# A change to a kernel

A Trainium2 kernel in Tile. Each change is traced through the code before it is run; then its result is given, and at the end why.

## The reference

~~~python
import jax, jax.numpy as jnp
from jax import lax
import numpy as np
D_MODEL = 1024
BATCH = 1
SEQ = 2048
DEPTH = 1
DEC_BATCH = 8
DEC_SEQ = 16
PAST_LEN = 2048
CHUNK = 64
MIX_WIDTH = D_MODEL
M_WIDTH = MIX_WIDTH // 2
S_WIDTH = MIX_WIDTH - M_WIDTH
M_HEADS = 4
M_DK = M_WIDTH // M_HEADS
M_DV = M_DK
S_GROUPS = 4
CONV_W = 3
D_FF = 4 * D_MODEL
N_MOD = 6
EPS = 1e-6
OFF_Q = 0
OFF_K = OFF_Q + M_WIDTH
OFF_V = OFF_K + M_WIDTH
OFF_O = OFF_V + M_WIDTH
OFF_I = OFF_O + M_WIDTH
OFF_F = OFF_I + M_HEADS
OFF_B = OFF_F + M_HEADS
OFF_C = OFF_B + S_WIDTH
OFF_X = OFF_C + S_WIDTH
N_IN = OFF_X + S_WIDTH
kernel_name = "hybrid_mlstm_shortconv_streaming_step"
def _rms(x):
    x32 = x.astype(jnp.float32)
    return (x32 * lax.rsqrt(jnp.mean(jnp.square(x32), axis=-1, keepdims=True) + EPS)).astype(x.dtype)
def _group_rms(x, groups):
    shp = x.shape
    xg = x.reshape(shp[:-1] + (groups, shp[-1] // groups))
    return _rms(xg).reshape(shp)
def _mlstm_chunk(carry, inp):
    C0, n0, m0 = carry
    q, k, v, logi, logf = inp
    L = q.shape[2]
    b = jnp.cumsum(logf, axis=-1)
    a = logi - b
    m = b + jnp.maximum(m0[..., None], lax.cummax(a, axis=2))
    causal = jnp.tril(jnp.ones((L, L), dtype=bool))
    logw = (b - m)[..., :, None] + a[..., None, :]
    w = jnp.exp(jnp.where(causal, logw, -jnp.inf))
    g = jnp.exp(b + m0[..., None] - m)
    s = jnp.einsum('bhtd,bhsd->bhts', q, k) * w
    num = g[..., None] * jnp.einsum('bhtd,bhde->bhte', q, C0) + jnp.einsum('bhts,bhse->bhte', s, v)
    den = g * jnp.einsum('bhtd,bhd->bht', q, n0) + jnp.sum(s, axis=-1)
    h = num / jnp.maximum(jnp.abs(den), jnp.exp(-m))[..., None]
    mL = m[..., -1]
    wend = jnp.exp(b[..., -1:] - mL[..., None] + a)
    decay = jnp.exp(b[..., -1] + m0 - mL)
    C1 = decay[..., None, None] * C0 + jnp.einsum('bhs,bhsd,bhse->bhde', wend, k, v)
    n1 = decay[..., None] * n0 + jnp.einsum('bhs,bhsd->bhd', wend, k)
    return (C1, n1, mL), h
def _mlstm(q, k, v, logi, logf, C0, n0, m0):
    Bsz, T, H = q.shape[0], q.shape[1], q.shape[2]
    L = CHUNK if T % CHUNK == 0 else T
    NC = T // L
    f32 = jnp.float32
    def blocks(t):
        t = t.astype(f32).reshape((Bsz, NC, L, H) + t.shape[3:])
        return jnp.moveaxis(t, (1, 3), (0, 2))
    carry0 = (C0.astype(f32), n0.astype(f32), m0.astype(f32))
    carry, h = lax.scan(_mlstm_chunk, carry0, (blocks(q), blocks(k), blocks(v), blocks(logi), blocks(logf)))
    h = jnp.moveaxis(h, (0, 2), (1, 3)).reshape(Bsz, T, H, M_DV)
    return h, carry
def _layer(x, c, C0, n0, m0, conv_prev, w_ada, b_ada, g1, w_in, b_in, conv_w, g_mix, w_out, g2, w_up, w_down):
    Bsz, T, _ = x.shape
    mod = jax.nn.silu(c) @ w_ada + b_ada
    sh1, sc1, gt1, sh2, sc2, gt2 = jnp.split(mod[:, None, :], N_MOD, axis=-1)
    h = _rms(x) * g1 * (1 + sc1) + sh1
    z = h @ w_in + b_in
    q = z[..., OFF_Q:OFF_K].reshape(Bsz, T, M_HEADS, M_DK)
    k = z[..., OFF_K:OFF_V].reshape(Bsz, T, M_HEADS, M_DK) * (M_DK ** -0.5)
    v = z[..., OFF_V:OFF_O].reshape(Bsz, T, M_HEADS, M_DV)
    o_pre = z[..., OFF_O:OFF_I]
    logi = z[..., OFF_I:OFF_F].astype(jnp.float32)
    logf = jax.nn.log_sigmoid(z[..., OFF_F:OFF_B].astype(jnp.float32))
    hm, (C1, n1, m1) = _mlstm(q, k, v, logi, logf, C0, n0, m0)
    hm = _group_rms(hm.astype(x.dtype).reshape(Bsz, T, M_WIDTH), M_HEADS) * jax.nn.sigmoid(o_pre)
    bg = z[..., OFF_B:OFF_C]
    u = z[..., OFF_C:OFF_X] * z[..., OFF_X:N_IN]
    ext = jnp.concatenate([conv_prev.astype(u.dtype), u], axis=1)
    yc = conv_w[0] * ext[:, 0:T]
    for j in range(1, CONV_W):
        yc = yc + conv_w[j] * ext[:, j:j + T]
    ys = _group_rms(bg * yc, S_GROUPS)
    mix = jnp.concatenate([hm, ys], axis=-1) * g_mix
    x = x + gt1 * (mix @ w_out)
    h2 = _rms(x) * g2 * (1 + sc2) + sh2
    x = x + gt2 * (jnp.square(jax.nn.relu(h2 @ w_up)) @ w_down)
    return x, (C1, n1, m1, ext[:, -(CONV_W - 1):])
def setup_inputs(seed: int = 0) -> dict:
    key = jax.random.key(seed)
    ks = jax.random.split(key, 20)
    d = D_MODEL
    def nrm(k, shape, s):
        return s * jax.random.normal(k, shape, jnp.float32)
    b_in = nrm(ks[12], (DEPTH, N_IN), 0.02).at[:, OFF_F:OFF_B].add(jnp.linspace(3.0, 6.0, M_HEADS))
    return {
        "x_prompt": nrm(ks[0], (BATCH, SEQ, d), 1.0),
        "x_sample": nrm(ks[1], (DEC_BATCH, DEC_SEQ, d), 1.0),
        "c_prompt": nrm(ks[2], (BATCH, d), 1.0),
        "c_sample": nrm(ks[3], (DEC_BATCH, d), 1.0),
        "state_C": nrm(ks[4], (DEPTH, DEC_BATCH, M_HEADS, M_DK, M_DV), 0.1),
        "state_n": nrm(ks[5], (DEPTH, DEC_BATCH, M_HEADS, M_DK), 0.1),
        "state_m": nrm(ks[6], (DEPTH, DEC_BATCH, M_HEADS), 0.5),
        "state_conv": nrm(ks[7], (DEPTH, DEC_BATCH, CONV_W - 1, S_WIDTH), 1.0),
        "w_ada": nrm(ks[8], (DEPTH, d, N_MOD * d), 0.5 * d ** -0.5),
        "b_ada": nrm(ks[9], (DEPTH, N_MOD * d), 0.02),
        "g_norm1": 1.0 + nrm(ks[10], (DEPTH, d), 0.02),
        "w_in": nrm(ks[11], (DEPTH, d, N_IN), d ** -0.5),
        "b_in": b_in,
        "conv_w": nrm(ks[13], (DEPTH, CONV_W, S_WIDTH), CONV_W ** -0.5),
        "g_mix_out": 1.0 + nrm(ks[14], (DEPTH, MIX_WIDTH), 0.02),
        "w_out": nrm(ks[15], (DEPTH, MIX_WIDTH, d), MIX_WIDTH ** -0.5),
        "g_norm2": 1.0 + nrm(ks[16], (DEPTH, d), 0.02),
        "w_up": nrm(ks[17], (DEPTH, d, D_FF), d ** -0.5),
        "w_down": nrm(ks[18], (DEPTH, D_FF, d), D_FF ** -0.5),
        "g_final": 1.0 + nrm(ks[19], (d,), 0.02),
    }
def reference(x_prompt, x_sample, c_prompt, c_sample, state_C, state_n, state_m, state_conv,
              w_ada, b_ada, g_norm1, w_in, b_in, conv_w, g_mix_out, w_out, g_norm2, w_up, w_down, g_final):
    xp, xs = x_prompt, x_sample
    bp = xp.shape[0]
    C0p = jnp.zeros((bp, M_HEADS, M_DK, M_DV), jnp.float32)
    n0p = jnp.zeros((bp, M_HEADS, M_DK), jnp.float32)
    m0p = jnp.zeros((bp, M_HEADS), jnp.float32)
    cv0p = jnp.zeros((bp, CONV_W - 1, S_WIDTH), xp.dtype)
    pC, pn, pm, pcv, sC, sn, sm, scv = [], [], [], [], [], [], [], []
    for l in range(DEPTH):
        wl = (w_ada[l], b_ada[l], g_norm1[l], w_in[l], b_in[l], conv_w[l], g_mix_out[l],
              w_out[l], g_norm2[l], w_up[l], w_down[l])
        xp, (C1, n1, m1, cb) = _layer(xp, c_prompt, C0p, n0p, m0p, cv0p, *wl)
        pC.append(C1); pn.append(n1); pm.append(m1); pcv.append(cb)
        xs, (C2, n2, m2, cb2) = _layer(xs, c_sample, state_C[l], state_n[l], state_m[l], state_conv[l], *wl)
        sC.append(C2); sn.append(n2); sm.append(m2); scv.append(cb2)
    y_prompt = _rms(xp) * g_final
    y_sample = _rms(xs) * g_final
    return (y_prompt, y_sample,
            jnp.stack(pC), jnp.stack(pn), jnp.stack(pm), jnp.stack(pcv),
            jnp.stack(sC), jnp.stack(sn), jnp.stack(sm), jnp.stack(scv))
_drawn_inputs = setup_inputs
def setup_inputs(seed=0):
    import zlib
    import numpy as np
    out = dict(_drawn_inputs(seed))
    spreads = {}
    factors = {'g_mix_out': 21.699, 'g_norm2': 6.222, 'g_final': 7.906}
    for name, (base, spread) in spreads.items():
        noise = np.random.default_rng([zlib.crc32(name.encode()), seed]).standard_normal(out[name].shape)
        drawn = base * np.exp(spread * noise) if base else spread * noise
        out[name] = __import__('jax').numpy.asarray(drawn.astype(out[name].dtype))
    for name, factor in factors.items():
        out[name] = (out[name] * factor).astype(out[name].dtype)
    return out
~~~

## The kernel

This version passes the check below. Parts that the changes do not touch are left out, as marked.

~~~python
from contextlib import ExitStack, nullcontext
import numpy as np
import concourse.bass as bass
import concourse.tile as tile
from concourse import mybir
from concourse._compat import with_exitstack
F32 = mybir.dt.float32
F32R = mybir.dt.float32r
AF = mybir.ActivationFunctionType
ALU = mybir.AluOpType
ADD, SUB, MUL, MAX, MIN = ALU.add, ALU.subtract, ALU.mult, ALU.max, ALU.min
D = 1024
KT = 8
H = 4
NB = 8
TS = 16
EPS = 1e-6
# ... lines 18 to 29 stand in the diff
for _n, _w in (("bch", 24), ("convw", 12), ("g1", 8), ("g2", 8), ("gf", 8), ("gmix", 8),
               ("ident", 128), ("maskp", 128), ("masks", 128), ("bmask", 2)):
    PK[_n] = (_o, _o + _w)
    _o += _w
PKW = _o
@with_exitstack
def tile_hybrid(ctx: ExitStack, tc: tile.TileContext, xT, cst, early, rows_in, vgb, wada,
                wq, wk, wo, wvg, wbcx, wout, wup, wdown, cn_in, conv_in,
                yT, pcn_o, pm_o, pconv_o, scn_o, sm_o, sconv_o):
    nc = tc.nc
# ... lines 40 to 50 stand in the diff
    bada = erl[:, 72:120].rearrange("p (v k) -> p v k", v=6)
    ones = const.tile([128, 128], F32, name="ones")
    dve.memset(ones, 1.0)
    onesr = const.tile([128, 128], F32R, name="onesr")
    dve.tensor_copy(onesr, ones)
    modT = const.tile([128, 6, KT, 9], F32, name="modT")
    W = {}
    def wload(key, src, shape, eng):
        n = int(np.prod(shape))
        raw = wraw.tile([128, 1040], F32, name="wraw", tag="wraw")
        nc.sync.dma_start(raw[:, :n], src)
        hi = wsp.tile([128, 1040], F32R, name="whi", tag="whi")
        lo = wsp.tile([128, 1040], F32R, name="wlo", tag="wlo")
        act.activation(hi[:, :n], raw[:, :n], AF.Copy)
        ins = eng.tensor_tensor(lo[:, :n], raw[:, :n], hi[:, :n].bitcast(F32), SUB).ins
        W[key] = tuple(z[:, :n].rearrange("p (a b) -> p a b", a=shape[0]) for z in (hi, lo))
        return ins
    sched = []
    def load(key, src, shape, eng=dve):
        sched.append(("load", (key, src, shape, eng)))
    def run(fn, *args):
        sched.append(("run", (fn, args)))
    def emit(ahead):
        loads = [e[1] for e in sched if e[0] == "load"]
        done = 0
        def fetch(upto):
            nonlocal done
            while done < min(upto, len(loads)):
                key, src, shape, eng = loads[done]
# ... lines 80 to 96 left out
    def mm3(out, lh, rh, first, last):
        pe.matmul(out, lh[0], rh[0], start=first, stop=False)
        pe.matmul(out, lh[0], rh[1], start=False, stop=False)
        pe.matmul(out, lh[1], rh[0], start=False, stop=last)
    def newton(out, v, y0, t, z=None, first=True):
        if first:
            dve.tensor_tensor(t, y0, y0, MUL)
        dve.scalar_tensor_tensor(t, t, -0.5, v, MUL, MUL)
        dve.scalar_tensor_tensor(out, t, 1.5, y0 if z is None else z, ADD, MUL)
    epst = const.tile([128, 1], F32, name="epst")
    dve.memset(epst, EPS)
    def rstd_parts(ps, n, scale):
        v = nrm.tile([128, 384], F32, name="rv", tag="rv")[:, :n]
        y0 = nrm.tile([128, 384], F32, name="ry", tag="ry")[:, :n]
        t = nrm.tile([128, 384], F32, name="rt", tag="rt")[:, :n]
        act.activation(y0, ps, AF.Ln, scale=scale, bias=epst)
        dve.tensor_scalar(v, ps, scale, EPS, MUL, ADD)
        act.activation(y0, y0, AF.Exp, scale=-0.5)
        act.activation(t, y0, AF.Square)
        return v, y0, t
    def sq_split(sq, n):
        hi = nrm.tile([128, 384], F32R, name="sqhi", tag="rt")[:, :n]
        lo = nrm.tile([128, 384], F32R, name="sqlo", tag="rv")[:, :n]
        act.activation(hi, sq, AF.Copy)
        dve.tensor_tensor(lo, sq, hi.bitcast(F32), SUB)
        return hi, lo
    def colsum(hl, n):
        ps = psm.tile([128, 512], F32, name="rms", tag="at")[:, :n]
        pe.matmul(ps, onesr, hl[0], start=True, stop=False)
        pe.matmul(ps, onesr, hl[1], start=False, stop=True)
        return ps
    def sq_add(acc, xk, first, n, eng=pool):
        if first:
            act.activation(acc, xk, AF.Square)
        else:
# ... lines 132 to 139 stand in the diff
    def rms_from(acc, n, out, split=False):
        if split:
            ps = colsum(sq_split(acc, n), n)
        else:
            ps = psm.tile([128, 512], F32, name="rms", tag="at")[:, :n]
            pe.matmul(ps, ones, acc, start=True, stop=True)
        v, y0, t = rstd_parts(ps, n, 1.0 / D)
        newton(out, v, y0, t, first=False)
    def rtile(n):
        return nrm.tile([128, 384], F32, name="rbca", tag="rbca")[:, :n]
    def modulate(xt, r, c0, c1, npr, vA, vB, hi, lo, on_act=False):
        n = c1 - c0
        np_ = min(c1, npr) - c0
        for k in range(KT):
            t = nrm.tile([128, 384], F32, name="mt", tag="mt", bufs=2)[:, :n]
            pool.tensor_tensor(t, xt[:, k, c0:c1], r[:, c0:c1], MUL)
            if np_ > 0 and on_act:
                act.activation(t[:, :np_], t[:, :np_], AF.Identity, scale=modT[:, vA, k, 0:1], bias=modT[:, vB, k, 0:1])
            elif np_ > 0:
                dve.tensor_scalar(t[:, :np_], t[:, :np_], modT[:, vA, k, 0:1], modT[:, vB, k, 0:1], MUL, ADD)
            if np_ < n:
                t3 = t[:, max(np_, 0):n].rearrange("p (b s) -> p b s", b=NB)
                dve.tensor_tensor(t3, t3, modT[:, vA, k, 1:9].unsqueeze(2).to_broadcast([128, NB, TS]), MUL)
                dve.tensor_tensor(t3, t3, modT[:, vB, k, 1:9].unsqueeze(2).to_broadcast([128, NB, TS]), ADD)
            act.activation(hi[:, k, c0:c1], t, AF.Copy)
            dve.tensor_tensor(lo[:, k, c0:c1], t, hi[:, k, c0:c1].bitcast(F32), SUB)
    def gated_add(ps, x, n, npr, v, c):
        if npr:
            dve.scalar_tensor_tensor(x[:, c, :npr], ps[:, :npr], modT[:, v, c, 0:1], x[:, c, :npr], MUL, ADD)
        if npr < n:
            t = nrm.tile([128, 128], F32, name="gat", tag="gat")
            t3 = t.rearrange("p (b s) -> p b s", b=NB)
# ... lines 172 to 178 stand in the diff
    x1s = [dram.tile([128, KT * n], F32, name=f"x1s{i}") for i, (_, n, _) in enumerate(BLOCKS)]
    x1r = [dram.tile([128, n], F32, name=f"x1r{i}") for i, (_, n, _) in enumerate(BLOCKS)]
    def seg(t0, n):
        return slice(KT * t0, KT * (t0 + n))
    def load_x(i):
        t0, n, _ = BLOCKS[i]
        x = pl.tile([128, XW], F32, name="x", tag="x", bufs=2)
        xfull[i] = x
        (nc.gpsimd if i == 0 else nc.sync).dma_start(x[:, :KT * n], xT[:, seg(t0, n)])
        return x[:, :KT * n].rearrange("p (k t) -> p k t", k=KT)
# ... lines 189 to 194 left out
    act.activation(sg, cT, AF.Exp, scale=-1.0)
# ... lines 196 to 205 left out
    g1, g2, gf, gmix = C("g1"), C("g2"), C("gf"), C("gmix")
    adaps = {}
    def ada_load(grp, s, raw=None):
        if raw is None:
            raw = pa.tile([128, 1032], F32, name="araw", tag=("araw", "cs0", "cs1")[s % 3])[:, :1024]
        nc.sync.dma_start(raw, wada[grp * 16 + s])
        W["ada", grp, s] = raw
    def ada_step(grp, s):
# ... lines 214 to 216 left out
        raw = W["ada", grp, s]
# ... lines 218 to 220 left out
    def ada_end(grp, half):
        sb = nrm.tile([128, 256], F32, name="adas", tag="mt", bufs=2)
# ... lines 223 to 230 left out
        for v2 in range(2):
            v = grp * 2 + v2
            src = pt[:, :, 64 * v2:64 * v2 + 64].rearrange("p b (j x) -> p j b x", j=2)[:, :, :, 0:9]
# ... lines 234 to 252 left out
    hcur = {}
# ... lines 254 to 260 left out
    def mod1(i, cuts):
        t0, n, smp = BLOCKS[i]
        npr = n - 128 if smp else n
        hi = pa.tile([128, KT, 384], F32R, name="hhi", tag="hhi")
        lo = pa.tile([128, KT, 384], F32R, name="hlo", tag="hlo")
        hcur[i] = (hi, lo)
        for c0, c1 in zip(cuts, cuts[1:]):
            modulate(xs[i], hcur["r", i], c0, c1, npr, 1, 0, hi, lo, i == 2)
    def mmtile(n):
        return psm.tile([128, 512], F32, name="mm", tag="mm", bufs=NMM)[:, :n]
    def proj(h, key, n, ps=None, k0=0, k1=KT, order=tuple(range(KT))):
        w = W[key]
        if ps is None:
            ps = mmtile(n)
        for j in range(k0, k1):
            k = order[j]
            mm3(ps, (w[0][:, k], w[1][:, k]), (h[0][:, k, :n], h[1][:, k, :n]), j == 0, j == KT - 1)
        return ps
    def plan_block(i):
        t0, n, smp = BLOCKS[i]
        nt = n // 128
        npr = n - 128 if smp else n
        last = i + 1 == len(BLOCKS)
# ... lines 284 to 434 left out
        def hd_s(c):
            Y = Z["hd", c]
# ... lines 437 to 445 left out
            kw = pa.tile([128, H, 128], F32, name="kw", tag="kw")
# ... lines 447 to 467 left out
        def hd_num_(c, heads):
            Y = Z["hd", c]
# ... lines 470 to 498 left out
        def hd_norm_(c):
            Y = Z["hd", c]
# ... lines 501 to 514 left out
        def hd_upd(c, heads, q=0):
            Y = Z["hd", c]
            kw, gb = Y["kw"], Y["gb"]
# ... lines 518 to 543 left out
        def hd_out(c):
            Y = Z["hd", c]
# ... lines 546 to 557 left out
        def cc(g):
# ... lines 559 to 568 left out
            if smp:
                us = pa.tile([128, NB, TS + 2], F32, name="us", tag="us")
# ... lines 571 to 582 left out
        def cb_(g):
# ... lines 584 to 586 left out
            sq = nrm.tile([128, 384], F32, name="csq", tag="sq", bufs=2)[:, :n]
# ... lines 588 to 595 left out
        def cend_(g):
            yb = Z["yb"]
            p2 = colsum(Z["csq"], n)
            v, y0, t = rstd_parts(p2, n, 1.0 / 128)
# ... lines 600 to 604 left out
        def mod1_after():
            with tc.issue_after(Z["last"][0]), tc.issue_after(Z["last"][1]):
                mod1(i + 1, [0, BLOCKS[i + 1][1]])
        def stats1_after():
            with tc.issue_after(Z["am"]):
                stats1(i + 1)
        def outp(c, k0, k1):
            ps = proj((Z["mhi"], Z["mlo"]), ("w", i, c), n, Z.get(("o", c)), k0, k1,
                      (4, 5, 0, 1, 2, 3, 6, 7))
            Z["o", c] = ps
            if k1 == KT:
                gated_add(ps, Z["x"], n, npr, 2, c)
# ... lines 617 to 623 stand in the diff
        run(begin)
        pos = 0
        def unit(fn, *a):
            nonlocal pos
            run(fn, *a)
            for f, aa in sides.get(pos, []):
                if f is ada_step:
                    load(None, aa, None)
                run(f, *aa)
# ... lines 633 to 687 left out
        if i == 0:
            run(warm)
            order = [0, 8, 1, 9, 2, 10, 11, 3, 12, 13, 14, 15, None, 4, 5]
# ... lines 691 to 707 left out
        for ch in "k0 q0 k1 q1 o0 k2 q2 k3 q3 o1 o2 o3".split():
            wt, fn = dict(k=(wk, kproj), q=(wq, qproj), o=(wo, oproj))[ch[0]]
# ... lines 710 to 725 left out
        if not last:
            run(mod1_after)
        for c in range(3, KT):
            load(("w", i, c), wout[c], (KT, 128), pool if c % 3 == 2 else dve)
            run(outp, c, 0, 8)
            if late:
                run(*late.pop(0))
        run(fin)
    def stats2_end(i):
        t0, n, _ = BLOCKS[i]
# ... lines 736 to 868 stand in the diff
        z = pl_.tile([128, w], F32, name=nm, tag=nm, bufs=2 if nm == "x" else 1)
        spots += [z[:, j * 1024:j * 1024 + 1024] for j in range(c_)]
    spots.append(pa.tile([128, 2, H, 128], F32, name="bc", tag="bc", bufs=2).rearrange("p a b c -> p (a b c)"))
    for s in range(8):
        ada_load(0, s, spots[s])
    w0lo = None
    for half in range(2):
        ins = wload(("vg", 0, half, 0), wvg[half * 2], (4, 260), dve if half else pool)
        w0lo = w0lo or ins
# ... lines 878 to 895 left out
    def first_mod_(half):
        ada_end(0, half)
        if half == 0:
            hcur[0] = tuple(pa.tile([128, KT, 384], F32R, name=nm, tag=nm) for nm in ("hhi", "hlo"))
        hi, lo = hcur[0]
        ks = slice(4 * half, 4 * half + 4)
        for c0 in (0, 128, 256):
            cs_ = slice(c0, c0 + 128)
# ... lines 904 to 906 left out
            dve.tensor_tensor(lo[:, ks, cs_], xh[:, ks, cs_], hi[:, ks, cs_].bitcast(F32), SUB)
        if half == 0:
            with tc.issue_after(w0lo):
                for k in range(4, KT):
                    pool.tensor_tensor(xh[:, k], xs[0][:, k], hcur["r", 0], MUL)
    def warm():
        z = psm.tile([128, 512], F32, name="warm", tag="at")
        for _ in range(10):
            pe.matmul(z[:, :128], ones, ones, start=True, stop=True)
# ... lines 916 to 931 stand in the diff
    f = {k: np.asarray(v) for k, v in inp.items()}
    dt = f["x_prompt"].dtype
    xp = f["x_prompt"].reshape(NTOK, D)
    x = np.concatenate([xp[:SPLIT], f["x_sample"].reshape(NB * TS, D), xp[SPLIT:]], 0)
    xT = np.concatenate([x[t0:t0 + n].reshape(n, KT, 128).transpose(2, 1, 0).reshape(128, KT * n)
                         for t0, n, _ in BLOCKS], 1)
    c = np.concatenate([f["c_prompt"], f["c_sample"]], 0)
    cT = c.reshape(9, KT, 128).transpose(2, 1, 0).reshape(128, 72)
    early = np.concatenate([cT, f["b_ada"][0].reshape(48, 128).T], 1)
# ... lines 941 to 943 left out
    def tiles(m):
        return m.reshape(KT, 128, -1, 128).transpose(2, 1, 0, 3).reshape(-1, 128, 1024)
    wq, wk, wo = tiles(w[:, 0:512]), tiles(w[:, 512:1024]), tiles(w[:, 1536:2048])
    bcx = np.stack([tiles(w[:, o:o + 512]) for o in (2056, 2568, 3080)], 1).reshape(12, 128, 1024)
    halves = []
    vgb = []
    for hf in range(2):
        vs = slice(1024 + 256 * hf, 1280 + 256 * hf)
        gs = slice(2048 + 4 * hf, 2052 + 4 * hf)
        m = np.concatenate([w[:, vs], w[:, gs]], 1)
        halves.append(m.reshape(2, 4, 128, 260).transpose(0, 2, 1, 3).reshape(2, 128, 1040))
        vgb += [b[vs], b[gs]]
# ... lines 956 to 963 stand in the diff
    maskp = np.where(t[None, :] >= t[:, None], 0.0, -1e30)
    masks = np.where((t[None, :] >= t[:, None]) & (t[None, :] // TS == t[:, None] // TS), 0.0, -1e30)
    bmask = (t[:, None] // TS % 2 == np.arange(2)[None, :]) * 1.0
    def pm8(v):
        return v.reshape(KT, 128).T
    cst = np.concatenate([bch, convw, pm8(f["g_norm1"][0]), pm8(f["g_norm2"][0]), pm8(f["g_final"]),
                          pm8(f["g_mix_out"][0]), np.eye(128).astype(dt), maskp.astype(dt), masks.astype(dt),
                          bmask.astype(dt)], 1)
    rmask = np.concatenate([np.arange(384) % 128 != 0, np.arange(128) % TS != 0]).astype(dt)
    rows = np.concatenate([np.broadcast_to(rmask, (4, 512)), f["state_m"][0].T], 1)
    cn = np.concatenate([f["state_C"][0], f["state_n"][0][..., None]], -1).transpose(2, 1, 0, 3)
    conv = f["state_conv"][0].reshape(NB, 2, 4, 128).transpose(3, 2, 0, 1)
    arrs = dict(xT=xT, cst=cst, early=early, rows_in=rows, vgb=vgb, wada=wada, wq=wq, wk=wk, wo=wo, wvg=wvg,
                wbcx=bcx, wout=wout, wup=wup, wdown=wdown, cn_in=cn, conv_in=conv)
# ... lines 978 to 984 stand in the diff
    sconv = r["sconv"].transpose(2, 3, 1, 0).reshape(1, NB, 2, 512)
    ns = NB * TS
    yp = np.concatenate([y[:SPLIT], y[SPLIT + ns:]], 0)
    outs = (yp[None], y[SPLIT:SPLIT + ns].reshape(NB, TS, D), pcn[None, None, :, :, :128], pcn[None, None, :, :, 128],
            r["pm"].reshape(1, 1, H), pconv, scn[None, ..., :128], scn[None, ..., 128],
            r["sm"].T[None], sconv)
    return tuple(np.ascontiguousarray(o) for o in outs)
def kernel(**inputs):
    import concourse.bacc as _bacc
# ... lines 994 to 998 left out
    args = [nc.dram_tensor(k, a.shape, _mybir.dt.from_np(a.dtype), kind="ExternalInput").ap()
            for k, a in arrays.items()]
    args += [nc.dram_tensor(k, s, F32, kind="ExternalOutput").ap() for k, s in _OUTS]
# ... lines 1002 to 1005 left out
~~~

## The check

Each version is built for the chip and then run in the instruction-level simulator with its race detector on. The run must end, and the outputs must be finite and agree with the reference within bounds. A version can fail by a data race, a semaphore race, a deadlock, NaN or inf, wrong values, a read of memory that it has not written, or a refusal by the build. The simulator fills memory that was never written with NaN and refuses most reads of bytes that still belong to an earlier tile. Tile gives a tile its slot at its first write; tiles of one tag take their slots in the order in which the code first writes them, while other ready work may be reordered; a deadlock over slots is found when the kernel is built. The race detector takes semaphore waits and drains, with what follows from them, as order. Queue order serves between TensorE's matmuls and transposes, except in the row-tile case below; on another engine it does not order a compute instruction's write after an earlier compute instruction's read, whatever the distance. It also counts as data races, when nothing orders them, two engines on one PSUM bank and 32-partition quadrant, reads included; two matmuls from different row tiles of one tiling mode into one bank and quadrant; and two Pool instructions in which different Q7 cores both read or both write the same 16 partitions, the cores being counted from each operand's start partition. A wait on an engine's compute instruction covers its earlier compute instructions. Most reads of SBUF or PSUM bytes last written under another tensor's name are refused, padding included.

## Change 1, to the kernel above

~~~diff
--- before.py
+++ after.py
@@ -18,12 +18,14 @@
 NTOK = 2048
 BLOCKS = [(0, 384, False), (384, 256, True), (640, 384, False), (1024, 384, False),
           (1408, 384, False), (1792, 384, False)]
-PARTS = [(2, 3), (4, 5), (0, 1)]
+HALVES = [(0, 364), (364, 364), (728, 364), (1092, 364), (1456, 360), (1816, 360)]
+HN = 364
 SPLIT = 512
 TOTAL = 2176
 PSUM = bass.MemoryType.PSUM
 DRAM = bass.MemoryType.DRAM
 NMM = 3
+QUAD = ((0, 0), (0, 1), (1, 1), (1, 0))
 NAT = 5
 PK = {}
 _o = 0
@@ -40,11 +42,13 @@
     act, dve, pool, pe = nc.scalar, nc.vector, nc.gpsimd, nc.tensor
     nc.scalar.preload_act_table_set('natural_log_exp_and_others')
     const = ctx.enter_context(tc.tile_pool(name="const", bufs=1))
-    wraw = ctx.enter_context(tc.tile_pool(name="wraw", bufs=4))
-    wsp = ctx.enter_context(tc.tile_pool(name="wsp", bufs=3))
-    nrm = ctx.enter_context(tc.tile_pool(name="nrm", bufs=1))
-    psm = ctx.enter_context(tc.tile_pool(name="psm", bufs=NAT, space=PSUM))
     dram = ctx.enter_context(tc.tile_pool(name="dram", bufs=1, space=DRAM))
+    acc5 = const.tile([128, 384], F32, name="acc5")
+    pA = ctx.enter_context(ExitStack())
+    wraw = pA.enter_context(tc.tile_pool(name="wraw", bufs=4))
+    wsp = pA.enter_context(tc.tile_pool(name="wsp", bufs=3))
+    nrm = pA.enter_context(tc.tile_pool(name="nrm", bufs=1))
+    psm = pA.enter_context(tc.tile_pool(name="psm", bufs=NAT, space=PSUM))
     erl = const.tile([128, 120], F32, name="erl")
     nc.sync.dma_start(erl, early)
     cT = erl[:, 0:72].rearrange("p (k r) -> p k r", k=KT)
@@ -132,8 +136,8 @@
             sq = nrm.tile([128, 384], F32, name="sq", tag="sq", bufs=2)[:, :n]
             act.activation(sq, xk, AF.Square)
             eng.tensor_tensor(acc, acc, sq, ADD)
-    def sumsq(xt, n, eng=pool):
-        acc = nrm.tile([128, 384], F32, name="sacc", tag="sacc")[:, :n]
+    def sumsq(xt, n, eng=pool, keep=False):
+        acc = acc5[:, :n] if keep else nrm.tile([128, 384], F32, name="sacc", tag="sacc")[:, :n]
         for k in range(KT):
             sq_add(acc, xt[:, k, :n], k == 0, n, eng)
         return acc
@@ -172,7 +176,6 @@
             dve.tensor_tensor(t3, ps[:, npr:n].rearrange("p (b s) -> p b s", b=NB),
                               modT[:, v, c, 1:9].unsqueeze(2).to_broadcast([128, NB, TS]), MUL)
             dve.tensor_tensor(x[:, c, npr:n], x[:, c, npr:n], t, ADD)
-    pA = ctx.enter_context(ExitStack())
     pl = pA.enter_context(tc.tile_pool(name="pl", bufs=1))
     pa = pA.enter_context(tc.tile_pool(name="pa", bufs=1))
     ctx.enter_context(tc.manual_schedule(engines={mybir.EngineType.PE}))
@@ -617,7 +620,7 @@
         def fin():
             x = Z["x"]
             nc.gpsimd.dma_start(x1s[i], x.rearrange("p k t -> p (k t)"))
-            hcur["acc2", i] = sumsq(x, n)
+            hcur["acc2", i] = sumsq(x, n, keep=last)
         sides = {}
         def at(pos, fn, *a):
             sides.setdefault(pos, []).append((fn, a))
@@ -736,133 +739,322 @@
         r = rtile(n)
         rms_from(hcur["acc2", i], n, r)
         nc.sync.dma_start(x1r[i], r)
+    def stats_last():
+        i = len(BLOCKS) - 1
+        n = BLOCKS[i][1]
+        nb, ps_ = B["nb"], B["ps"]
+        ps = ps_.tile([128, 512], F32, name="st", tag="st")[:, :n]
+        pe.matmul(ps, ones, acc5[:, :n], start=True, stop=True)
+        v = nb.tile([128, 384], F32, name="bv", tag="bv")[:, :n]
+        y0 = nb.tile([128, 384], F32, name="by", tag="by")[:, :n]
+        t = nb.tile([128, 384], F32, name="bt", tag="bt")[:, :n]
+        r = nb.tile([128, 384], F32, name="br", tag="br")[:, :n]
+        rstd_into(ps, v, y0, t, r)
+        nc.sync.dma_start(x1r[i], r)
+    def rstd_into(ps, v, y0, t, r):
+        act.activation(y0, ps, AF.Ln, scale=1.0 / D, bias=epst)
+        dve.tensor_scalar(v, ps, 1.0 / D, EPS, MUL, ADD)
+        act.activation(y0, y0, AF.Exp, scale=-0.5)
+        act.activation(t, y0, AF.Square)
+        newton(r, v, y0, t, first=False)
     B = {}
-    def open_b():
+    NP = len(HALVES) // 2
+    us = [[dram.tile([128, 2, 7 * HALVES[2 * p][1]], F32, name=f"us{p}_{g}") for g in range(8)] for p in range(NP)]
+    def pieces(t0, n):
+        for i, (b0, bn, _) in enumerate(BLOCKS):
+            lo, hi = max(t0, b0), min(t0 + n, b0 + bn)
+            if lo < hi:
+                yield i, lo - b0, hi - lo, lo - t0
+    def segments(t0, n):
+        cuts = sorted({t0, t0 + n, *(c for c in (SPLIT, SPLIT + NB * TS) if t0 < c < t0 + n)})
+        return [(a - t0, b - t0, SPLIT <= a < SPLIT + NB * TS) for a, b in zip(cuts, cuts[1:])]
+    def split_w(key, src, lo_eng):
+        hi = B["wl"].tile([128, 512], F32R, name="whi", tag="whi")
+        lo = B["wl"].tile([128, 512], F32R, name="wlo", tag="wlo")
+        act.activation(hi, src, AF.Copy)
+        lo_eng.tensor_tensor(lo, src, hi.bitcast(F32), SUB)
+        W[key] = tuple(z.rearrange("p (a b) -> p a b", a=4) for z in (hi, lo))
+    def fetch_w(u, src):
+        raw = []
+        for h in range(2):
+            t = B["wr"].tile([128, 1024], F32, name="wraw", tag="wraw", bufs=4)
+            nc.sync.dma_start(t, src[:, h * 1024:h * 1024 + 1024])
+            raw.append(t)
+        W["raw", u] = raw
+    ORDER = (1, 6, 5, 7, 2, 4, 3)
+    def prep_w(u, q):
+        r0, r1 = W["raw", u]
+        a11, a12, a22, a21 = r0[:, 0:512], r0[:, 512:1024], r1[:, 0:512], r1[:, 512:1024]
+        def comb(i, x, y, op):
+            t = B["wr"].tile([128, 512], F32, name=f"ws{i}", tag=f"ws{i}")
+            dve.tensor_tensor(t, x, y, op)
+            W["s", u, i] = t
+            return t
+        i = ORDER[q]
+        if i == 1:
+            src = a11
+        elif i == 6:
+            src = comb(2, comb(1, a21, a22, ADD), a11, SUB)
+        elif i == 5:
+            src = W["s", u, 1]
+        elif i == 7:
+            src = comb(3, a11, a21, SUB)
+        elif i == 2:
+            src = a12
+        elif i == 4:
+            src = a22
+        else:
+            src = comb(4, a12, W["s", u, 2], SUB)
+        split_w((u, i), src, pool)
+    def mm12(out, w, x, first):
+        seq = [(w[k][a], x[k][b]) for k in range(len(w)) for a, b in ((0, 0), (0, 1), (1, 0))]
+        for z, (lh, rh) in enumerate(seq):
+            pe.matmul(out, lh, rh, start=first and z == 0, stop=z == len(seq) - 1, skip_group_check=not first)
+    def open_up():
         pA.close()
-        B["l"] = ctx.enter_context(tc.tile_pool(name="pbl", bufs=1, reuse_waits="tile"))
-        B["l"].tile([128, 16], F32, name="pad")
-        B["p"] = ctx.enter_context(tc.tile_pool(name="pbe", bufs=1, reuse_waits="tile"))
-    def plan_part(part):
-        ch = [(t0, n, n - 128 if smp else n) for t0, n, smp in (BLOCKS[j] for j in PARTS[part])]
-        lastp = part == 2
-        def pre(part=part, ch=ch):
-            pool_ = B["l"] if part % 2 else B["p"]
-            for ci, (t0, n, npr) in enumerate(ch):
-                a = pool_.tile([128, KT * 384], F32, name=f"acc{ci}{part % 2}", tag=f"acc{ci}{part % 2}")
-                nc.sync.dma_start(a[:, :KT * n], x1s[PARTS[part][ci]])
-                r = nrm.tile([128, 384], F32, name="r2", tag="rv" if ci == 0 else "rbca")
-                nc.sync.dma_start(r[:, :n], x1r[PARTS[part][ci]])
-                B["acc", part, ci] = a[:, :KT * n].rearrange("p (k t) -> p k t", k=KT)
-                B["r", part, ci] = r[:, :n]
-        def mod2(part=part, ch=ch):
-            for ci, (t0, n, npr) in enumerate(ch):
-                hi = B["p"].tile([128, KT, 384], F32R, name=f"h2hi{ci}", tag=f"h2hi{ci}")
-                lo = B["p"].tile([128, KT, 384], F32R, name=f"h2lo{ci}", tag=f"h2lo{ci}")
-                modulate(B["acc", part, ci], B["r", part, ci], 0, n, npr, 4, 3, hi, lo)
-                B["h", part, ci] = (hi, lo)
-        def up_tiles(p):
-            pool_ = B["l"] if p % 2 else B["p"]
-            for ci in range(2):
-                B["u", ci, p % 2] = tuple(pool_.tile([128, 4, 384], F32R, name=f"u{z}{ci}{p % 2}",
-                                                     tag=f"u{z}{ci}{p % 2}") for z in ("hi", "lo"))
-        def up(p, f, ci):
-            n = ch[ci][1]
-            us = B["u", ci, p % 2]
-            ps = proj(B["h", part, ci], ("up", part, p, f), n)
-            rl = nrm.tile([128, 384], F32, name="sq", tag="sq", bufs=2)[:, :n]
-            act.activation(rl, ps, AF.Relu)
-            pool.tensor_tensor(rl, rl, rl, MUL)
-            act.activation(us[0][:, f, :n], rl, AF.Copy)
-            dve.tensor_tensor(us[1][:, f, :n], rl, us[0][:, f, :n].bitcast(F32), SUB)
-        def down(p, cp, c2, ci, key):
-            t0, n, npr = ch[ci]
-            us, w = B["u", ci, p % 2], W[key]
-            c = cp * 2 + c2
-            cs_ = slice(c2 * 128, c2 * 128 + 128)
-            ps = psm.tile([128, 512], F32, name="dn", tag="at")[:, :n]
-            for k in range(4):
-                mm3(ps, (w[0][:, k, cs_], w[1][:, k, cs_]), (us[0][:, k, :n], us[1][:, k, :n]), k == 0, k == 3)
-            tail = lastp and ci == 1
-            with tc.high_priority() if lastp and p == 7 else nullcontext():
-                gated_add(ps, B["acc", part, ci], n, npr, 5, c)
-                if p == 7:
-                    if c == 0:
-                        B["sa", ci] = nrm.tile([128, 384], F32, name="sacc", tag="mt" if ci else "sacc", bufs=1 + ci)[:, :n]
-                    if tail and c == 7:
-                        B["sb"] = nrm.tile([128, 384], F32, name="sq", tag="sq", bufs=2)[:, :n]
-                        act.activation(B["sb"], B["acc", part, ci][:, c], AF.Square)
+        up = B["up"] = ctx.enter_context(ExitStack())
+        def p(name, **kw):
+            return up.enter_context(tc.tile_pool(name=name, reuse_waits="tile", **kw))
+        B["ct"] = p("bct", bufs=2)
+        B["nb"] = p("bnb", bufs=1)
+        B["h"] = p("bh", bufs=1)
+        B["stg"] = p("bstg", bufs=1)
+        B["wr"] = p("bwr", bufs=1)
+        B["wl"] = p("bwl", bufs=9)
+        B["ps"] = p("bps", bufs=1, space=PSUM)
+    def stage_load(p):
+        n = HALVES[2 * p][1]
+        st = B["stg"].tile([128, 5, 4, HN], F32, name="stg", tag="stg")
+        r = B["stg"].tile([128, 2, HN], F32, name="rst", tag="rst")
+        B["st"] = st
+        for c in range(2):
+            t0, _ = HALVES[2 * p + c]
+            for i, off, ln, at in pieces(t0, n):
+                src = x1s[i].rearrange("p (k t) -> p k t", k=KT)
+                for kh in range(2):
+                    nc.sync.dma_start(st[:, c + 2 * kh, :, at:at + ln], src[:, 4 * kh:4 * kh + 4, off:off + ln])
+                nc.sync.dma_start(r[:, c, at:at + ln], x1r[i][:, off:off + ln])
+        B["r"] = r
+    def stage_mod(p, c, kh):
+        t0, n = HALVES[2 * p + c]
+        x = B["st"][:, c + 2 * kh, :, :n]
+        pool.tensor_tensor(x, x, B["r"][:, c, :n].unsqueeze(1).to_broadcast([128, 4, n]), MUL)
+        for k in range(4):
+            kk = 4 * kh + k
+            for a, b, smp in segments(t0, n):
+                z = x[:, k, a:b]
+                if smp:
+                    z3 = z.rearrange("p (b s) -> p b s", b=NB)
+                    dve.tensor_tensor(z3, z3, modT[:, 4, kk, 1:9].unsqueeze(2).to_broadcast([128, NB, TS]), MUL)
+                    dve.tensor_tensor(z3, z3, modT[:, 3, kk, 1:9].unsqueeze(2).to_broadcast([128, NB, TS]), ADD)
+                else:
+                    act.activation(z, z, AF.Identity, scale=modT[:, 4, kk, 0:1], bias=modT[:, 3, kk, 0:1])
+    def stage_split(p, q):
+        n = HALVES[2 * p][1]
+        st = B["st"]
+        b11, b12, b21, b22, t2 = (st[:, j, :, :n] for j in range(5))
+        i = ORDER[q]
+        if i == 1:
+            src = b11
+        elif i == 6:
+            dve.tensor_tensor(b12, b12, b11, SUB)
+            dve.tensor_tensor(t2, b22, b12, SUB)
+            src = t2
+        elif i == 5:
+            src = b12
+        elif i == 7:
+            dve.tensor_tensor(b11, t2, b11, SUB)
+            src = b11
+        elif i == 2:
+            src = b21
+        elif i == 4:
+            dve.tensor_tensor(b21, b21, t2, SUB)
+            src = b21
+        else:
+            src = b22
+        hi = B["h"].tile([128, 4, HN], F32R, name=f"h{i}hi", tag=f"h{i}hi")[:, :, :n]
+        lo = B["h"].tile([128, 4, HN], F32R, name=f"h{i}lo", tag=f"h{i}lo")[:, :, :n]
+        act.activation(hi, src, AF.Copy)
+        (pool if q in (2, 5) else dve).tensor_tensor(lo, src, hi.bitcast(F32), SUB)
+        B["hc", i] = (hi, lo)
+    def up_unit(p, j, between):
+        n = HALVES[2 * p][1]
+        u = ("u", p, j)
+        ct = B["ct"].tile([128, 7, n], F32, name="ct", tag="ct")
+        banks = [B["ps"].tile([128, 512], F32, name=f"bk{z}", tag=f"bk{z}", bufs=2)[:, :n] for z in range(3)]
+        where = {1: 0, 2: 0, 6: 1, 7: 1, 4: 1, 5: 2, 3: 2}
+        begun = {1, 6, 5}
+        c11, c12, c21, c22 = (ct[:, z] for z in (0, 1, 2, 3))
+        for q, i in enumerate(ORDER):
+            w, h = W[u, i], B["hc", i]
+            bk = banks[where[i]]
+            mm12(bk, [(w[0][:, k], w[1][:, k]) for k in range(4)], [(h[0][:, k], h[1][:, k]) for k in range(4)],
+                 i in begun)
+            if i == 1:
+                act.activation(c21, bk, AF.Copy)
+            elif i == 6:
+                dve.tensor_tensor(c12, c21, bk, ADD)
+            elif i == 7:
+                dve.tensor_tensor(c22, c21, bk, ADD)
+                dve.tensor_tensor(c22, c22, banks[2], ADD)
+            elif i == 2:
+                act.activation(c11, bk, AF.Relu)
+            elif i == 4:
+                dve.tensor_tensor(c21, c21, bk, ADD)
+            elif i == 3:
+                dve.tensor_tensor(c12, c12, bk, ADD)
+            between(q)
+        act.activation(ct[:, 1:4], ct[:, 1:4], AF.Relu)
+        act.activation(ct[:, 0:4], ct[:, 0:4], AF.Square)
+        dve.tensor_tensor(c12, c12, c11, SUB)
+        dve.tensor_tensor(ct[:, 4], c22, c12, SUB)
+        dve.tensor_tensor(ct[:, 5:7], ct[:, 4:5].to_broadcast([128, 2, n]), ct[:, 0:3:2], SUB)
+        nc.sync.dma_start(us[p][j // 2][:, j % 2], ct.rearrange("p a b -> p (a b)"))
+    SLOT = {1: 0, 2: 2, 3: 3, 5: 1, 6: 4, 7: 5, 4: 6}
+    def open_down():
+        B["up"].close()
+        def p(name, **kw):
+            return ctx.enter_context(tc.tile_pool(name=name, reuse_waits="tile", **kw))
+        B["acc"] = p("dacc", bufs=1)
+        B["y"] = p("dy", bufs=1)
+        B["nb"] = p("dnb", bufs=1)
+        B["uc"] = p("duc", bufs=1)
+        B["wr"] = p("dwr", bufs=1)
+        B["wl"] = p("dwl", bufs=8)
+        B["ps"] = p("dps", bufs=1, space=PSUM)
+    def u_load(p, g, q):
+        n = HALVES[2 * p][1]
+        i = ORDER[q]
+        raw = B["uc"].tile([128, 2, HN], F32, name="ur", tag="ur", bufs=5)[:, :, :n]
+        nc.sync.dma_start(raw, us[p][g][:, :, SLOT[i] * n:SLOT[i] * n + n])
+        hi = B["uc"].tile([128, 2, HN], F32R, name="uhi", tag="uhi", bufs=9)[:, :, :n]
+        lo = B["uc"].tile([128, 2, HN], F32R, name="ulo", tag="ulo", bufs=9)[:, :, :n]
+        act.activation(hi, raw, AF.Copy)
+        dve.tensor_tensor(lo, raw, hi.bitcast(F32), SUB)
+        B["uh", p, g, i] = (hi, lo)
+    def down_half(p, g, cd, between):
+        n = HALVES[2 * p][1]
+        u = ("d", p, g, cd)
+        for q, i in enumerate(ORDER):
+            w, x = W[u, i], B["uh", p, g, i]
+            ps = B["ps"].tile([128, 2, 512], F32, name="dn", tag="dn", bufs=3)[:, :, :n]
+            for c2 in range(2):
+                mm12(ps[:, c2], [(w[0][:, 2 * c2 + k], w[1][:, 2 * c2 + k]) for k in range(2)],
+                     [(x[0][:, k], x[1][:, k]) for k in range(2)], True)
+            if g == 0:
+                B["a", p, i, cd] = B["acc"].tile([128, 2, HN], F32, name=f"a{i}{cd}", tag=f"a{i}{cd}")[:, :, :n]
+                act.activation(B["a", p, i, cd], ps, AF.Copy)
+            else:
+                a = B["a", p, i, cd]
+                dve.tensor_tensor(a, a, ps, ADD)
+            between(q)
+    def y_load(p):
+        n = HALVES[2 * p][1]
+        y = B["y"].tile([128, 2, KT, n], F32, name="y", tag="y")
+        B["yt"] = y
+        for c in range(2):
+            t0, _ = HALVES[2 * p + c]
+            for i, off, ln, at in pieces(t0, n):
+                src = x1s[i].rearrange("p (k t) -> p k t", k=KT)
+                nc.sync.dma_start(y[:, c, :, at:at + ln], src[:, :, off:off + ln])
+    def combine(p, cd):
+        a = {i: B["a", p, i, cd] for i in ORDER}
+        n = HALVES[2 * p][1]
+        dve.tensor_tensor(a[6], a[6], a[1], ADD)
+        dve.tensor_tensor(a[1], a[1], a[2], ADD)
+        dve.tensor_tensor(a[7], a[7], a[6], ADD)
+        dve.tensor_tensor(a[6], a[6], a[5], ADD)
+        dve.tensor_tensor(a[5], a[5], a[7], ADD)
+        dve.tensor_tensor(a[4], a[4], a[7], ADD)
+        dve.tensor_tensor(a[3], a[3], a[6], ADD)
+        for ch, mh, z in ((0, 0, 1), (1, 0, 3), (0, 1, 4), (1, 1, 5)):
+            t0, _ = HALVES[2 * p + ch]
+            for c2 in range(2):
+                k = 4 * mh + 2 * cd + c2
+                y = B["yt"][:, ch, k]
+                for b0, b1, smp in segments(t0, n):
+                    d, yy = a[z][:, c2, b0:b1], y[:, b0:b1]
+                    if smp:
+                        d3 = d.rearrange("p (b s) -> p b s", b=NB)
+                        dve.tensor_tensor(d3, d3, modT[:, 5, k, 1:9].unsqueeze(2).to_broadcast([128, NB, TS]), MUL)
+                        dve.tensor_tensor(yy, yy, d, ADD)
                     else:
-                        sq_add(B["sa", ci], B["acc", part, ci][:, c], c == 0, n)
-                    if tail and c < 3:
-                        act.activation(B["acc", part, ci][:, c], B["acc", part, ci][:, c], AF.Copy, scale=gf[:, c:c + 1])
-        def final_tail():
-            t0, n, npr = ch[1]
-            a = B["acc", part, 1]
-            ps = psm.tile([128, 512], F32, name="rms", tag="at")[:, :n]
-            pe.matmul(ps, ones, B["sa", 1], start=True, stop=False)
-            pe.matmul(ps, ones, B["sb"], start=False, stop=True)
-            v, y0, t = rstd_parts(ps, n, 1.0 / D)
-            r = rtile(n)
-            newton(r, v, y0, t, first=False)
-            for k0, k1 in ((3, 5), (0, 3), (5, 7), (7, 8)):
-                for k in range(k0, k1):
-                    if k < 3:
-                        pool.tensor_tensor(a[:, k], a[:, k], r, MUL)
-                    else:
-                        dve.scalar_tensor_tensor(a[:, k], a[:, k], gf[:, k:k + 1], r, MUL, MUL)
-                nc.sync.dma_start(yT[:, KT * t0 + k0 * n:KT * t0 + k1 * n], a[:, k0:k1].rearrange("p k t -> p (k t)"))
-        def final(ci):
-            t0, n, npr = ch[ci]
-            a = B["acc", part, ci]
-            r = rtile(n)
-            rms_from(B["sa", ci], n, r, not lastp)
-            hk = KT // 2
-            for q in range(2):
-                for k in range(q * hk, q * hk + hk):
-                    dve.scalar_tensor_tensor(a[:, k], a[:, k], gf[:, k:k + 1], r, MUL, MUL)
-                nc.sync.dma_start(yT[:, KT * t0 + q * hk * n:KT * t0 + (q + 1) * hk * n],
-                                  a[:, q * hk:q * hk + hk].rearrange("p k t -> p (k t)"))
-        def ups(p, side=()):
-            run(up_tiles, p)
-            order = [(f, ci) for f in range(4) for ci in range(2)]
-            if part == 0 and p == 0:
-                order = [(0, 0), (1, 0), (2, 0), (0, 1), (1, 1), (2, 1), (3, 0), (3, 1)]
-            for j, (f, ci) in enumerate(order):
-                if ci == 0:
-                    load(("up", part, p, f), wup[p * 4 + f], (KT, 128))
-                run(up, p, f, ci)
-                for pos, fn, a in side:
-                    if pos == j:
-                        run(fn, *a)
-        def downs(p):
-            if lastp and p == 7:
-                for ci in range(2):
-                    for cp in range(4):
-                        key = ("dn", part, p, cp, ci)
-                        load(key, wdown[p * 4 + cp], (4, 256))
-                        for c2 in range(2):
-                            run(down, p, cp, c2, ci, key)
-                            if ci == 1 and cp == 0 and c2 == 1:
-                                run(final, 0)
-                run(final_tail)
-                return
-            for cp in range(4):
-                key = ("dn", part, p, cp)
-                load(key, wdown[p * 4 + cp], (4, 256))
-                for c2 in range(2):
-                    for ci in range(2):
-                        run(down, p, cp, c2, ci, key)
-        def body(side0):
-            ups(0, side0)
-            for p in range(7):
-                ups(p + 1)
-                if p == 4 and not lastp:
-                    run(B["plan", part + 1][0])
-                downs(p)
-            if not lastp:
-                run(B["plan", part + 1][1])
-            downs(7)
-        B["plan", part] = (pre, mod2, body, final)
+                        dve.scalar_tensor_tensor(yy, d, modT[:, 5, k, 0:1], yy, MUL, ADD)
+                sq = B["nb"].tile([128, HN], F32, name="bsq", tag="bsq", bufs=2)[:, :n]
+                if cd == 0 and mh == 0 and c2 == 0:
+                    B["ss", ch] = B["nb"].tile([128, HN], F32, name=f"ss{ch}", tag=f"ss{ch}")[:, :n]
+                    act.activation(B["ss", ch], y, AF.Square)
+                else:
+                    act.activation(sq, y, AF.Square)
+                    pool.tensor_tensor(B["ss", ch], B["ss", ch], sq, ADD)
+    def final(p, ch):
+        t0, n = HALVES[2 * p + ch]
+        nb = B["nb"]
+        ps = B["ps"].tile([128, 512], F32, name="st", tag="st", bufs=2)[:, :n]
+        pe.matmul(ps, ones, B["ss", ch], start=True, stop=True)
+        v, y0, t, r = (nb.tile([128, HN], F32, name=f"f{z}", tag=f"f{z}")[:, :n] for z in "vytr")
+        rstd_into(ps, v, y0, t, r)
+        y = B["yt"]
+        for q in range(4):
+            for k in (2 * q, 2 * q + 1):
+                dve.scalar_tensor_tensor(y[:, ch, k], y[:, ch, k], gf[:, k:k + 1], r, MUL, MUL)
+            nc.sync.dma_start(yT[:, KT * t0 + 2 * q * n:KT * t0 + (2 * q + 2) * n],
+                              y[:, ch, 2 * q:2 * q + 2].rearrange("p k t -> p (k t)"))
+    def phase_b():
+        open_up()
+        ups = [(p, j) for p in range(NP) for j in range(16)]
+        stage_load(0)
+        fetch_w(("u", 0, 0), wup[0])
+        for c, kh in ((0, 0), (1, 0), (1, 1), (0, 1)):
+            stage_mod(0, c, kh)
+        for q in range(7):
+            stage_split(0, q)
+            prep_w(("u", 0, 0), q)
+        for z, (p, j) in enumerate(ups):
+            nxt = ups[z + 1] if z + 1 < len(ups) else None
+            if nxt:
+                fetch_w(("u", *nxt), wup[nxt[1]])
+            if j == 11 and p + 1 < NP:
+                stage_load(p + 1)
+            def between(q, p=p, j=j, nxt=nxt):
+                if nxt:
+                    prep_w(("u", *nxt), q)
+                if p + 1 < NP:
+                    if j in (13, 14) and q in (1, 4):
+                        stage_mod(p + 1, *((0, 0), (1, 0), (1, 1), (0, 1))[2 * (j - 13) + (q == 4)])
+                    if j == 15:
+                        stage_split(p + 1, q)
+                if z == 0 and q == 2:
+                    stats_last()
+            up_unit(p, j, between)
+        open_down()
+        ds = [(p, g, cd) for p in range(NP) for g in range(8) for cd in range(2)]
+        fetch_w(("d", *ds[0]), wdown[0])
+        for q in range(7):
+            u_load(0, 0, q)
+            prep_w(("d", *ds[0]), q)
+        for z, (p, g, cd) in enumerate(ds):
+            nxt = ds[z + 1] if z + 1 < len(ds) else None
+            if nxt:
+                fetch_w(("d", *nxt), wdown[2 * nxt[1] + nxt[2]])
+            if g == 6 and cd == 0:
+                y_load(p)
+            def between(q, p=p, g=g, cd=cd, nxt=nxt):
+                if nxt:
+                    prep_w(("d", *nxt), q)
+                    if cd == 1:
+                        u_load(nxt[0], nxt[1], q)
+                if g == 7 and cd == 1 and q == 1:
+                    combine(p, 0)
+                if p and g == 0 and cd == 0 and q == 4:
+                    final(p - 1, 0)
+                if p and g == 0 and cd == 1 and q == 0:
+                    final(p - 1, 1)
+            down_half(p, g, cd, between)
+            if g == 7 and cd == 1:
+                combine(p, 1)
+        final(NP - 1, 0)
+        final(NP - 1, 1)
     spots = []
     for pl_, nm, w, c_ in ((pa, "hhi", 3072, 3), (pa, "hlo", 3072, 3), (pl, "x", XW, 3), (pa, "kT", 1536, 1),
                            (pa, "qT", 1536, 1), (pa, "sig", 1536, 1), (pl, "mlo", 3072, 3)):
@@ -916,16 +1108,8 @@
     run(first_mod, 0)
     for i in range(len(BLOCKS)):
         plan_block(i)
-    for part in range(3):
-        plan_part(part)
-    run(open_b)
-    run(B["plan", 0][0])
-    run(B["plan", 0][1])
-    B["plan", 0][2]([(2, stats2_end, (len(BLOCKS) - 1,))])
-    for part in (1, 2):
-        f = B["plan", part - 1][3]
-        B["plan", part][2]([(2, f, (0,)), (7, f, (1,))])
     emit(3)
+    phase_b()
 _OUTS = [("yT", (128, KT * TOTAL)), ("pcn", (128, H, 129)), ("pm", (H, 1)), ("pconv", (128, 4, 2)),
          ("scn", (128, H, NB, 129)), ("sm", (H, NB)), ("sconv", (128, 4, NB, 2))]
 def _layout(inp):
@@ -956,8 +1140,10 @@
     wvg = np.concatenate(halves, 0)
     vgb = np.concatenate(vgb)[None]
     wout = tiles(f["w_out"][0])
-    wup = tiles(f["w_up"][0])
-    wdown = f["w_down"][0].reshape(8, 4, 128, 4, 256).transpose(0, 3, 2, 1, 4).reshape(32, 128, 1024)
+    u6 = f["w_up"][0].reshape(2, 4, 128, 2, 16, 128)
+    wup = np.stack([u6[kh, :, :, mh].transpose(2, 1, 0, 3) for mh, kh in QUAD], 2).reshape(16, 128, 2048)
+    d7 = f["w_down"][0].reshape(2, 8, 2, 128, 2, 2, 2, 128)
+    wdown = np.stack([d7[kh, :, :, :, mh].transpose(0, 3, 2, 4, 1, 5) for mh, kh in QUAD], 3).reshape(16, 128, 2048)
     bch = np.concatenate([b[o:o + 512].reshape(4, 128).T for o in (0, 512, 1536, 2056, 2568, 3080)], 1)
     convw = f["conv_w"][0].reshape(3, 4, 128).transpose(2, 1, 0).reshape(128, 12)
     t = np.arange(128)
@@ -978,7 +1164,7 @@
     return {k: np.ascontiguousarray(v) for k, v in arrs.items()}
 def _unlayout(r):
     y = np.concatenate([r["yT"][:, KT * t0:KT * (t0 + n)].reshape(128, KT, n).transpose(2, 1, 0).reshape(n, D)
-                        for t0, n, _ in BLOCKS], 0)
+                        for t0, n in HALVES], 0)
     pcn = r["pcn"].transpose(1, 0, 2)
     scn = r["scn"].transpose(2, 1, 0, 3)
     pconv = r["pconv"].transpose(2, 1, 0).reshape(1, 1, 2, 512)
~~~

### Trace

1. Hunks in order.
 - Constants: `PARTS` goes; `HALVES` (six token ranges, 364 or 360 wide), `HN = 364` and `QUAD` come.
 - Pools: `wraw`, `wsp`, `nrm`, `psm` move into `pA`; `acc5` joins `const`; `dram` opens earlier.
 - `sumsq` gains `keep`; the old `pA` line goes; `fin` passes `keep=last`.
 - Phase B is rewritten. `open_up` makes pools `bct, bnb, bh, bstg, bwr, bwl, bps`; `up_unit` runs seven products into PSUM tags `bk0..bk2`, then writes DRAM `us`. `open_down` makes `dacc, dy, dnb, duc, dwr, dwl, dps`; `down_half` accumulates seven products in SBUF, and `combine` forms four quadrants.
 - The driver calls `phase_b()` after `emit(3)`.
 - Host: `wup` and `wdown` become 16 x 128 x 2048 in quadrant order; `_unlayout` walks `HALVES`.

2. Token cover: 4*364 + 2*360 = 2176 = `TOTAL`. For p = 0, half 0 is 0..364, inside block 0. Half 1 is 364..728: block 0 gives 20 columns at 0, block 1 gives 256 at 20, block 2 gives 88 at 276, total 364. The sample range 512..640 lies in half 1, so `segments(364, 364)` gives (0,148), (148,276) sample, (276,364). The middle one is 128 wide, as `b=NB` with TS = 16 needs. p = 2 has halves of 360 each, equal widths. Covered.

3. Weight layout. `QUAD` is (mh,kh) = (0,0),(0,1),(1,1),(1,0). `prep_w` names `a11, a12` from `r0` and `a22, a21` from `r1`: matches. For `wup`, `u6[kh,:,:,mh]` has axes (k,p,j,m), transposed to (j,p,k,m), stacked at axis 2 to (j,p,quad,k,m): 4*4*128 = 2048 columns. For `wdown`, `d7[kh,:,:,:,mh]` is (g,k,p,cd,c2,m), which becomes (g,cd,p,quad,c2,k,m). Row index is 2g+cd, as `wdown[2 * nxt[1] + nxt[2]]`, and `w[0][:, 2 * c2 + k]` agrees. No quadrant is negated on the host.

4. Products on the weight side: S1 = A21+A22, S2 = S1-A11, S3 = A11-A21, S4 = A12-S2. They multiply under i = 5, 6, 7, 3; plain A11, A12, A22 go with 1, 2, 4.

5. Up side activations. `st` index c+2*kh gives b11, b12, b21, b22. At i = 6, b12 becomes T1 = B12-B11 and t2 = B22-T1. At i = 7, b11 = T2-B11 = B22-B12. At i = 4, `dve.tensor_tensor(b21, b21, t2, SUB)` gives B21-T2. So here product 4 is A22(B21-T2).

6. Up combination by bank. Bank 0: P1, copied to c21, then P1+P2 goes to c11 by Relu. Bank 1: P6, then P6+P7, then P6+P7+P4. Bank 2: P5, then P5+P3. c12 = P1+P6, then + P5+P3. c22 = P1+P6+P7+P5. c21 = P1+P6+P7+P4. Expanding, P1+P6+P7 = A21B11 + A22T2; adding A22(B21-T2) yields A21B11+A22B21. The ADD is right with this sign.

7. Is accumulation safe in those banks? `begun = {1, 6, 5}` gives the first matmul of each bank start; products 7, 2, 4, 3 use start false over the same columns. The PSUM page of the Trainium skill says such matmuls add where the written bit is set and that a synchronised read mid-group is allowed. Each bank holds one group, and the start clears no other group's bank.

8. What is stored for down? After Relu and Square, ct0..3 = B11,B12,B21,B22 of the hidden matrix. `dve.tensor_tensor(c12, c12, c11, SUB)` makes ct1 = T1. ct4 = c22-c12 = B22-T1 = T2. The next line, `ct[:, 4:5]...` minus `ct[:, 0:3:2]`, picks slots 0 and 2: ct5 = T2-B11 and ct6 = T2-B21. `SLOT` sends i = 5 to 1, 2 to 2, 3 to 3, 6 to 4, 7 to 5, 4 to 6. All seven name the intended operand, but slot 6 is T2-B21, the opposite sign of step 5.

9. Does anything in down restore that sign? `u_load` copies raw into `hi` and takes raw-hi as `lo`, no scale. `prep_w` uses `src = a22` unchanged for i = 4. `down_half` does Copy at g = 0 and `dve.tensor_tensor(a, a, ps, ADD)` later. Hence a[4] = A22(T2-B21), summed over g.
 `combine` in order: a6 = P1+P6; a1 = P1+P2; a7 = P1+P6+P7; a6 = P1+P6+P5; a5 = that a7 + P5; then `dve.tensor_tensor(a[4], a[4], a[7], ADD)`. This gives A21B11 + A22T2 + A22(T2-B21) = A21B11 + 2*A22*T2 - A22*B21. The needed quadrant is a7 minus a4. The two differ by 2*A22(T2-B21), which is not small: T2 is B22-B12+B11 of squared activations.

10. Where does it go? `for ch, mh, z in (..., (0, 1, 4), ...)`: half 0 of each pair, output rows k = 4..7. `yy` takes gate times that value, then the final RMS spreads the error over all 1024 columns of those tokens. Values remain finite. Every pair p has it, on every schedule.

11. Does something stop the run earlier? PSUM in up: 3 tags x 2 + `st` = 7 banks; down: `dn` 2 banks x 3 + `st` x 2 = 8. Both fit.
 SBUF in up, bytes per partition: ct 20416, nb 6144, h 14*5824 = 81536, stg 29120+2912, wr 16384+8192, wl 18*2048 = 36864; sum 201568. Printed constants: acc5 1536, erl 480, ones and onesr 1024, modT 1728, packed constants 454*4 = 1816 (32-byte padding gives 1824), epst 32; sum 6624. Total 208192 against about 208 KiB. The roughly 4,600 left must hold the constants in omitted lines, which cannot be formed.
 Down: acc 14*2912 = 40768, y 23296, nb 8*1472 = 11776, uc 23*2912 = 66976, wr 24576, wl 32768; sum 200160, a little lower.

12. Slots. `bwl` has 9: seven live, and `prep_w(next, q)` follows the matmuls of q, so each new tile waits on already issued reads. `wraw` bufs 4 holds two units. `uhi`/`ulo` bufs 9 work likewise, `u_load` following product q with cd = 1. `acc` of pair p+1 is written at g = 0, after `combine(p, 1)` was issued. `y` of p+1 loads at g = 6, after both `final(p)`. No cycle appears.

13. First reads: `x1r[5]` is written by `stats_last` in unit 0; its reader `stage_load(2)` comes at pair 1, j = 11. `acc5` is filled by `fin` of the last block. `ct` slots 0..3 are all written before Relu and Square; `us` rows j = 0, 1 are written before group 0 is loaded. The 2-source ops with PSUM take one PSUM input each, for example `c21, bk` and `c22, banks[2]`. Pool touches only SBUF.

14. Weighing: the sign of product 4 in down is certain on every schedule. The tight space in up is only possible, resting on omitted constants. No race or unwritten read was met. The forecast is a completed run whose `y_prompt` and `y_sample` are finite and far off.

Verdict before the run: it gives wrong values (chance of passing: 3 in 100).

### Result

The version gave wrong values.

~~~text
output 0 (1, 2048, 1024): relative error 8.179e-01 (under 2e-2 is asked for); farthest at (0, 935, 1017): 72.51944732666016 for -68.0623779296875
output 1 (8, 16, 1024): relative error 2.304e-06 (under 2e-2 is asked for); farthest at (7, 4, 822): -30.6129150390625 for -30.61269760131836
output 2 (1, 1, 4, 128, 128): relative error 3.306e-06 (under 2e-2 is asked for); farthest at (0, 0, 3, 6, 94): 2.811128854751587 for 2.811138153076172
output 3 (1, 1, 4, 128): relative error 2.931e-06 (under 2e-2 is asked for); farthest at (0, 0, 3, 41): 1.893034815788269 for 1.8930437564849854
output 4 (1, 1, 4): relative error 6.570e-07 (under 2e-2 is asked for); farthest at (0, 0, 2): 4.020364284515381 for 4.020361423492432
output 5 (1, 1, 2, 512): relative error 7.523e-07 (under 2e-2 is asked for); farthest at (0, 0, 0, 30): 2.8042709827423096 for 2.8042666912078857
output 6 (1, 8, 4, 128, 128): relative error 2.564e-06 (under 2e-2 is asked for); farthest at (0, 4, 2, 6, 32): -0.9296924471855164 for -0.9296987652778625
output 7 (1, 8, 4, 128): relative error 2.239e-06 (under 2e-2 is asked for); farthest at (0, 3, 0, 121): -0.19281956553459167 for -0.1928221434354782
output 8 (1, 8, 4): relative error 7.114e-07 (under 2e-2 is asked for); farthest at (0, 3, 0): 0.9556697010993958 for 0.9556662440299988
output 9 (1, 8, 2, 512): relative error 7.336e-07 (under 2e-2 is asked for); farthest at (0, 5, 1, 107): -7.496628284454346 for -7.4966230392456055
~~~

## Trying a fix

Step 9 found it. Output 0, 8.179e-01, is worst at prompt token 935, column 1063 with the samples counted, inside 728..1092, a half 0. Output 1's 2.304e-06 fits half 1, contradicting step 14. The repair subtracts in `combine`, matching the stored sign.

~~~diff
--- before.py
+++ after.py
@@ -966,5 +966,5 @@
         dve.tensor_tensor(a[6], a[6], a[5], ADD)
         dve.tensor_tensor(a[5], a[5], a[7], ADD)
-        dve.tensor_tensor(a[4], a[4], a[7], ADD)
+        dve.tensor_tensor(a[4], a[7], a[4], SUB)
         dve.tensor_tensor(a[3], a[3], a[6], ADD)
         for ch, mh, z in ((0, 0, 1), (1, 0, 3), (0, 1, 4), (1, 1, 5)):
~~~

With the patch a[4] becomes A21B11 + A22T2 - A22(T2-B21) = A21B11 + A22B21, the quadrant that half 0 needs. The line still reads the same two tiles and overwrites one element by element, as `b11` does in `stage_split`, so no space, slot or order changes. The other three quadrants never use a[4]. A second fault in output 0 could hide under this error, but output 1 came out right through the same code, which makes that unlikely. Chance of passing: 96 in 100.

The patched version passed the check.

The run confirms the cure: with the order reversed and SUB in place of ADD, all outputs are within bounds, and nothing of the seven-product scheme is given up. No order, tile or buffer is added. Output 1 had not gone through all of the same code, as the try says it had: products 2 and 4 of down feed only half 0, and the samples take the `if smp:` branch. It is the pass that rules out a second fault in output 0 large enough to break its bound. The up side's own ADD needs no mending, because `stage_split` forms B21-T2 there. The pass does not show that the version fits on every build or that its other hunks are right one by one; the patched version was not run on a chip.

## Why change 1 failed

The rule is that the operand's stored sign fixes the operation in the combination: a product of A22 with T2-B21 has to be subtracted, one of A22 with B21-T2 added. Up stores the first form for down in `ct[:, 5:7]`, while `stage_split` gives up itself the second. Before the change no such sign existed, since `down` passed plain products straight to `gated_add`. A chip would compute the same wrong sum.

The trace in hindsight. Steps 8 and 9 decided it: the sign stored in slot 6, followed through `u_load` and `down_half` to the ADD. Step 14 is false where it says "`y_prompt` and `y_sample` are finite and far off": output 1 agrees at 2.304e-06, because step 2 had already placed the sample range in half 1 and step 10 had confined the error to half 0. The byte sums of step 11 recount to 201568, 208192 and 200160. The doubt over omitted constants is settled for this build, since the version ran. The race and slot checks of steps 7, 12 and 13 are borne out by the patched version passing; on a chip, not run.

To carry over. When a product is put together from sums and differences of operands, as in a Strassen-type scheme, expand each output quadrant with the operand signs actually stored, and check which token ranges use the quadrant before naming the affected outputs.
